# A change to a kernel

A Trainium2 kernel in raw Bass for eight cores. Each change is traced through the code before it is run; then its result is given, and at the end why.

## The inputs

From the reference program:

~~~python
D_MODEL = 1024
BATCH = 2
SEQ = 8192
DEPTH = 1
POOL_WIDTH = D_MODEL // 2
POOL_WINDOWS = (2, 4, 8, 16)
N_POOL_GROUPS = len(POOL_WINDOWS)
POOL_GROUP = POOL_WIDTH // N_POOL_GROUPS
ATTN_WIDTH = D_MODEL // 2
N_HEADS = 4
HEAD_DIM = ATTN_WIDTH // (2 * N_HEADS)
V_DIM = 2 * HEAD_DIM
Q_BLOCK = 128
N_BRANCHES = 2
D_FF = 4 * D_MODEL
IN_WIDTH = POOL_WIDTH + 2 * ATTN_WIDTH + N_HEADS * V_DIM + N_BRANCHES * D_MODEL
EPS = 1e-6
def setup_inputs(seed: int = 0) -> dict:
    key = jax.random.key(seed)
    ks = jax.random.split(key, 20)
    f32 = jnp.float32
    nrm = lambda k, shape, s: (jax.random.normal(k, shape, f32) * s).astype(f32)
    return {
        "x": nrm(ks[0], (BATCH, SEQ, D_MODEL), 1.0),
        "norm1_g": 1.0 + nrm(ks[1], (DEPTH, D_MODEL), 0.05),
        "w_in": nrm(ks[2], (DEPTH, D_MODEL, IN_WIDTH), D_MODEL ** -0.5),
        "gate_b": nrm(ks[3], (DEPTH, N_BRANCHES * D_MODEL), 0.02),
        "pool_w": nrm(ks[4], (DEPTH, N_POOL_GROUPS, POOL_GROUP, POOL_GROUP), POOL_GROUP ** -0.5),
        "pool_scale": 1.0 + nrm(ks[5], (DEPTH, POOL_WIDTH), 0.05),
        "q_norm_g": 1.0 + nrm(ks[6], (DEPTH, HEAD_DIM), 0.05),
        "k_norm_g": 1.0 + nrm(ks[7], (DEPTH, HEAD_DIM), 0.05),
        "lambda_q1": nrm(ks[8], (DEPTH, HEAD_DIM), 0.1),
        "lambda_k1": nrm(ks[9], (DEPTH, HEAD_DIM), 0.1),
        "lambda_q2": nrm(ks[10], (DEPTH, HEAD_DIM), 0.1),
        "lambda_k2": nrm(ks[11], (DEPTH, HEAD_DIM), 0.1),
        "subln_g": 1.0 + nrm(ks[12], (DEPTH, V_DIM), 0.05),
        "w_branch_a": nrm(ks[13], (DEPTH, POOL_WIDTH, D_MODEL), POOL_WIDTH ** -0.5),
        "w_branch_b": nrm(ks[14], (DEPTH, N_HEADS * V_DIM, D_MODEL), (N_HEADS * V_DIM) ** -0.5),
        "w_out": nrm(ks[15], (DEPTH, D_MODEL, D_MODEL), D_MODEL ** -0.5),
        "norm2_g": 1.0 + nrm(ks[16], (DEPTH, D_MODEL), 0.05),
        "w_ff1": nrm(ks[17], (DEPTH, D_MODEL, D_FF), D_MODEL ** -0.5),
        "w_ff2": nrm(ks[18], (DEPTH, D_FF, D_MODEL), D_FF ** -0.5),
    }
~~~

## The kernel

This version passes the check below. Parts that the changes do not touch are left out, as marked.

~~~python
import math
from contextlib import ExitStack
import numpy as np
import concourse.bass as bass
import concourse.mybir as mybir
from concourse.bass_utils import run_bass_kernel_spmd
from concourse.alu_op_type import AluOpType as ALU
F32 = mybir.dt.float32
BF16 = mybir.dt.bfloat16
U8 = mybir.dt.uint8
AF = mybir.ActivationFunctionType
D = 1024
SEQ = 8192
NCORES = 8
SCALE = 0.125
EPS = 1e-6
SLOPES = [2.0 ** (-8.0 * (h + 1) / 4) for h in range(4)]
LAMBDA_INIT = 0.8 - 0.6 * math.exp(-0.3 * 0)
POOL_W = (2, 4, 8, 16)
NEG = -30000.0
NG = 16
NDIST = 16
def bcol(d, r, h):
    return (d * 4 + r) * 4 + h
ENGS = ("sync", "act", "pool", "dve", "pe")
class Tok:
    __slots__ = ("name", "w", "r", "dead")
    def __init__(self, name=""):
        self.name = name
        self.w = None
        self.r = {}
        self.dead = False
class Mem:
    def __init__(self):
        self.regs = []
    def tok(self, off, n, name=""):
        new = Tok(name)
        keep = []
        for lo, hi, o in self.regs:
            if lo < off + n and off < hi:
                o.dead = True
                for ins in ([o.w] if o.w is not None else []) + list(o.r.values()):
                    cur = new.r.get(ins.stream)
                    if cur is None or cur.idx < ins.idx:
                        new.r[ins.stream] = ins
                if not (off <= lo and hi <= off + n):
                    keep.append((lo, hi, o))
            else:
                keep.append((lo, hi, o))
        keep.append((off, off + n, new))
        self.regs = keep
        return new
class Ins:
    __slots__ = ("eng", "fn", "waits", "stream", "idx", "signal")
    def __init__(self, eng, fn, stream):
        self.eng = eng
        self.fn = fn
        self.waits = []
        self.stream = stream
        self.idx = None
        self.signal = False
class Prog:
    def __init__(self):
        self.q = {e: [] for e in ENGS}
        self.streams = {}
        self.waited = {e: {} for e in ENGS}
        self.pending = {e: [] for e in ENGS}
    def barrier(self):
        lasts = [st[-1] for st in self.streams.values() if st]
        for e in ENGS:
            self.pending[e] = list(lasts)
    def emit(self, eng, fn, reads=(), writes=(), stream=None):
        is_dma = stream is not None
        sname = stream if is_dma else eng
        ins = Ins(eng, fn, sname)
        st = self.streams.setdefault(sname, [])
        ins.idx = len(st)
        deps = []
        for t in list(reads) + list(writes):
            assert not t.dead, t.name
        for t in reads:
            if t.w is not None:
                deps.append(t.w)
        for t in writes:
            if t.w is not None:
                deps.append(t.w)
            deps.extend(t.r.values())
        if self.pending[eng]:
            deps.extend(self.pending[eng])
            self.pending[eng] = []
        wd = self.waited[eng]
        need = {}
        for d in deps:
            if (not is_dma) and eng == "pe" and d.stream == "pe":
                continue
            if d.stream not in ENGS:
                d = self.streams[d.stream][-1]
            if wd.get(d.stream, -1) >= d.idx:
                continue
            if need.get(d.stream) is None or need[d.stream].idx < d.idx:
                need[d.stream] = d
        for sn, d in need.items():
            d.signal = True
            wd[sn] = d.idx
            ins.waits.append(d)
        st.append(ins)
        for t in reads:
            t.r[sname] = ins
        for t in writes:
            t.w = ins
            t.r = {}
        self.q[eng].append(ins)
        return ins
    def finalize(self, nc, sems, final_waits):
        val = {}
        for sname, st in self.streams.items():
# ... lines 117 to 126 left out
        def run(eng):
            e = engobj[eng]
            for ins in self.q[eng]:
                for d in ins.waits:
                    e.wait_ge(sems[d.stream], val[id(d)])
                r = ins.fn(e)
                if ins.signal:
                    r.then_inc(sems[ins.stream], 16 if ins.stream not in ENGS else 1)
            for d in final_waits.get(eng, ()):
                e.wait_ge(sems[d.stream], val[id(d)])
        return run
def I(name, *a, **k):
    return lambda e: getattr(e, name)(*a, **k)
class Alloc:
    def __init__(self, ranges):
        self.ranges = [[lo, hi] for lo, hi in ranges]
    def get(self, n):
        n = (n + 63) // 64 * 64
        for r in self.ranges:
            if r[1] - r[0] >= n:
                o = r[0]
                r[0] += n
                return o
        raise RuntimeError(f"arena OOM for {n}: {self.ranges}")
SCRATCH = 8192
ARENA_BYTES = 212736 + 16384 - SCRATCH
GB = 8256
VS = 130
def build_nc():
    nc = bass.Bass("TRN2", target_bir_lowering=False, dynamic_dma_scratch_size=SCRATCH)
    def din(name, shape):
        return nc.dram_tensor(name, shape, F32, kind="ExternalInput").ap()
    xkv = din("xkv", [SEQ, D])
    xhalo = din("xhalo", [256, D])
    biastab = din("biastab", [128, NDIST * 16])
    corr = din("corr", [128, 64])
    w_in = din("w_in", [D, 4096])
    gate_b = din("gate_b", [128, 16])
    pool_w = din("pool_w", [512, 128])
    pool_scale = din("pool_scale", [128, 4])
    g1c = din("g1c", [128, 8])
    g1b = din("g1b", [128, D])
    g2b = din("g2b", [128, D])
    gq = din("gq", [128, 1])
    gk = din("gk", [128, 1])
    lam = din("lam", [128, 256])
    subg = din("subg", [128, 1])
    w_a = din("w_a", [512, D])
    w_b = din("w_b", [512, D])
    w_o = din("w_o", [D, D])
    w_1 = din("w_1", [D, 4096])
    w_2 = din("w_2", [4096, D])
    cst = din("cst", [128, 3 * 128])
    out = nc.dram_tensor("out", [2048, D], F32, kind="ExternalOutput").ap()
    x1s = nc.dram_tensor("x1s", [2048, D], F32, kind="Internal").ap()
    def dbf(name, shape):
        return nc.dram_tensor(name, shape, BF16, kind="Internal").ap()
# ... lines 184 to 186 left out
    P = Prog()
    M = Mem()
    es = ExitStack()
    with es:
        arena = es.enter_context(nc.sbuf_tensor("arena", [128, ARENA_BYTES], U8))
        psum = es.enter_context(nc.psum_tensor("psum", [128, 4096], F32))
        stream_names = list(ENGS) + ["ld_c0", "ld_c1", "ld_cp", "ldx0", "ldx1", "ldx2", "lws0", "lws1", "lws2",
                                     "pc0", "pc1", "pc2", "pc3", "lw0", "lw1", "lw2", "ldn0", "ldn1", "ldr0", "ldr1",
                                     "sx0", "sx1", "sx2", "sx3", "ldo0", "ldo1", "so0", "so1", "ld_g2"] + [f"lf{i}" for i in range(8)]
        sems = {n: es.enter_context(nc.semaphore(n)) for n in stream_names}
        block = es.enter_context(nc.Block())
        def view(off, shape, dt):
            esz = 4 if dt == F32 else 2
            n = 1
            for d_ in shape:
                n *= d_
            v = arena[:, off:off + n * esz].bitcast(dt)
            if len(shape) == 2:
                return v.rearrange("p (a b) -> p a b", b=shape[1])
            if len(shape) == 1:
                return v
            return v.rearrange("p (a b c) -> p a b c", b=shape[1], c=shape[2])
        def bank(i):
            return psum[:, 512 * i:512 * (i + 1)]
        tb = [Tok(f"bank{i}") for i in range(8)]
        rr = [0]
        def nb():
            i = rr[0]
            rr[0] = (i + 1) % 8
            return i
# ... lines 217 to 219 left out
        o_bias = A0.get(NDIST * 16 * 4)
        KV0 = A0.get(NG * GB)
        Q0 = A0.get(16384)
        T0 = A0.get(0)
        ident = view(o_ident, [128], BF16)
        blk64 = view(o_blk, [128], BF16)
        tri = view(o_tri, [128], BF16)
        small = view(o_small, [128], F32)
        biasv = view(o_bias, [NDIST * 16], F32)
        R = [KV0 + 4 * GB * i for i in range(4)]
        t_const = Tok("const"); t_small = Tok("small"); t_bias = Tok("bias"); t_tri = Tok("tri")
        t_g1c = Tok("g1c"); t_lamc = Tok("lamc"); t_subg = Tok("subg")
        for i, o_, t_ in ((0, o_ident, t_const), (2, o_blk, t_const), (1, o_tri, t_tri)):
            P.emit("pool", I("dma_start", out=view(o_, [128], BF16), in_=cst[:, 128 * i:128 * (i + 1)]),
                   writes=[t_], stream="ld_cp")
        P.emit("sync", I("dma_start", out=small[:, 28:36], in_=g1c), writes=[t_g1c], stream="ld_c0")
        KTg = [view(KV0 + g * GB, [4, 512], BF16) for g in range(NG)]
        Vg = [view(KV0 + g * GB + 4096, [4, 4 * VS], BF16) for g in range(NG)]
        QT = [view(Q0 + 4096 * s, [4, 512], BF16) for s in range(4)]
        t_KT = [None] * NG
        t_V = [None] * NG
        t_Q = [M.tok(Q0 + 4096 * s, 4096, f"Q{s}") for s in range(4)]
        o_wm = [T0, T0 + 8192, T0 + 16384]
        o_hT = [T0 + 24576, T0 + 32768]
        o_xs = [T0 + 40960 + 4096 * i for i in range(3)]
        o_hb = [T0 + 53248, T0 + 55296]
        o_sq = [T0 + 57344, T0 + 58368]
        o_lnr = [T0 + 59392, T0 + 61440]
        o_hTh = T0 + 63488
        wv, wk, wq = [view(o, [8, 512], BF16) for o in o_wm]
        t_wm = [M.tok(o, 8192, "wm") for o in o_wm]
        xs = [view(o, [1024], F32) for o in o_xs]; t_xs = [M.tok(o, 4096, "xs") for o in o_xs]
        hbs = [view(o, [1024], BF16) for o in o_hb]; t_hb = [M.tok(o, 2048, "hb") for o in o_hb]
        hTs = [view(o, [8, 512], BF16) for o in o_hT]
        t_hTa = [M.tok(o, 8192, "hTa") for o in o_hT]
        t_hT = [[Tok("hT") for _ in range(4)] for _ in range(2)]
        sqs = [view(o, [512], BF16) for o in o_sq]; t_sq = [M.tok(o, 1024, "sq") for o in o_sq]
        lnr = [view(o, [512], F32) for o in o_lnr]; t_lnr = [M.tok(o, 2048, "lnr") for o in o_lnr]
        hTh = view(o_hTh, [8, 256], BF16); t_hTh = M.tok(o_hTh, 4096, "hTh")
        t_sc = [Tok(f"sc{i}") for i in range(8)]
        t_ro = [Tok(f"ro{i}") for i in range(16)]
        ssi = [0]
        blkctr = [0]
        def norm_stats(src, t_src, junk, t_junk, dstcol, t_dst):
            c = ssi[0] % 8
            ssi[0] += 1
            ss = small[:, 8 + c:9 + c]
            P.emit("act", I("activation", out=junk, in_=src, func=AF.Square, accum_out=ss),
                   reads=[t_src], writes=[t_junk, t_sc[c]])
            lnv = small[:, dstcol:dstcol + 1] if dstcol is not None else small[:, 16 + c:17 + c]
            t_l = t_dst if dstcol is not None else t_sc[c]
            wl = [t_l] if t_l is t_sc[c] else [t_l]
            P.emit("act", I("activation", out=lnv, in_=ss, func=AF.Ln, scale=1.0 / D, bias=EPS),
                   reads=[t_sc[c]], writes=wl)
            P.emit("act", I("activation", out=lnv, in_=lnv, func=AF.Exp, scale=-0.5),
                   reads=[t_l], writes=wl)
            return lnv, t_l
        def norm_B(hb, t_hb_, dst, t_dst, bi):
            bkb = bank(bi).bitcast(BF16)
            for kc in range(8):
                P.emit("pe", I("transpose", out=bkb[:, kc * 128:(kc + 1) * 128],
                               in_=hb[:, kc * 128:(kc + 1) * 128], identity=ident),
                       reads=[t_hb_, t_const], writes=[tb[bi]])
            src = bkb.rearrange("p (k t) -> p k t", t=128)
            P.emit("dve", I("tensor_copy", out=dst, in_=src), reads=[tb[bi]], writes=t_dst)
        def sched_AB(Apieces, NA, NB_, a_at, b_at):
            for i, a in enumerate(Apieces):
                a()
                for k in range(len(NB_)):
                    if b_at[k] == i:
                        NB_[k]()
                for k in range(len(NA)):
                    if a_at[k] == i:
                        NA[k]()
        def norm_pieces(srcs):
            NA, NB_ = [], []
            for (src, dst, t_dst, own) in srcs:
                st = {}
                def pa(src=src, own=own, st=st):
                    x_ = blkctr[0] % 3
                    k = blkctr[0] % 2
                    blkctr[0] += 1
                    st["k"] = k
                    P.emit("sync", I("dma_start", out=xs[x_], in_=src), writes=[t_xs[x_]], stream=f"ldx{x_}")
                    lnv, t_l = norm_stats(xs[x_], t_xs[x_], hbs[k], t_hb[k],
                                          36 + own if own is not None else None, t_ro[own] if own is not None else None)
                    P.emit("dve", I("tensor_scalar", out=hbs[k], in0=xs[x_], scalar1=lnv, scalar2=None, op0=ALU.mult),
                           reads=[t_xs[x_], t_l], writes=[t_hb[k]])
                def pb(dst=dst, t_dst=t_dst, st=st):
                    norm_B(hbs[st["k"]], t_hb[st["k"]], dst, t_dst, nb())
                NA.append(pa)
                NB_.append(pb)
            return NA, NB_
        def group_srcs(g):
            hs = g % 2
            return [(xkv[(g * 4 + r) * 128:(g * 4 + r + 1) * 128, :], hTs[hs][:, :, r * 128:(r + 1) * 128],
                     [t_hT[hs][r]], g if r == 0 else None) for r in range(4)]
        qk_ctr = [0]
        pend = []
        def flush_pend(keep):
            while len(pend) > keep:
                pend.pop(0)()
        def proj_pieces(g):
            hs = g % 2
            hT = hTs[hs]
            th = t_hT[hs]
            t_KT[g] = M.tok(KV0 + g * GB, 4096, f"KT{g}")
            if t_V[g] is None:
                t_V[g] = M.tok(KV0 + g * GB + 4096, 4 * 4 * VS * 2, f"V{g}")
            def norm_tail(bi, gcol, dst, t_dst, srcv):
                sl = qk_ctr[0] % 2
                qk_ctr[0] += 1
                P.emit("act", I("activation", out=sqs[sl], in_=bank(bi), func=AF.Square),
                       reads=[tb[bi]], writes=[t_sq[sl]])
                def fin():
                    bj = nb()
                    P.emit("pe", I("matmul", bank(bj), lhsT=blk64, rhs=sqs[sl], start=True, stop=True),
                           reads=[t_const, t_sq[sl]], writes=[tb[bj]])
                    P.emit("act", I("activation", out=lnr[sl], in_=bank(bj), func=AF.Ln, scale=1.0 / 64, bias=EPS),
                           reads=[tb[bj]], writes=[t_lnr[sl]])
                    P.emit("act", I("activation", out=lnr[sl], in_=lnr[sl], func=AF.Exp, scale=-0.5),
                           reads=[t_lnr[sl]], writes=[t_lnr[sl]])
                    lv = lnr[sl] if srcv is bank else lnr[sl].rearrange("p (h t) -> p h t", t=128)
                    bv = bank(bi) if srcv is bank else bank(bi).rearrange("p (h t) -> p h t", t=128)
                    P.emit("dve", I("scalar_tensor_tensor", out=dst, in0=bv, scalar=small[:, gcol:gcol + 1], in1=lv,
                                    op0=ALU.mult, op1=ALU.mult),
                           reads=[tb[bi], t_lnr[sl], t_small], writes=[t_dst])
                pend.append(fin)
            def v_piece(r):
                def piece():
                    flush_pend(0)
                    bi = nb()
                    for kc in range(8):
                        P.emit("pe", I("matmul", bank(bi), lhsT=hT[:, kc, r * 128:(r + 1) * 128], rhs=wv[:, kc, :],
                                       start=(kc == 0), stop=(kc == 7)),
                               reads=[t_wm[0], th[r]], writes=[tb[bi]])
                    P.emit("dve", I("tensor_copy", out=Vg[g][:, r, :].rearrange("p (h e) -> p h e", e=VS)[:, :, 0:128],
                                    in_=bank(bi).rearrange("p (h e) -> p h e", e=128)),
                           reads=[tb[bi]], writes=[t_V[g]])
                return piece
            def k_piece(h):
                def piece():
                    bi = nb()
                    for kc in range(8):
                        P.emit("pe", I("matmul", bank(bi), lhsT=wk[:, kc, h * 128:(h + 1) * 128], rhs=hT[:, kc, :],
                                       start=(kc == 0), stop=(kc == 7)),
                               reads=[t_wm[1]] + th, writes=[tb[bi]])
                    flush_pend(0)
                    norm_tail(bi, 1, KTg[g][:, h, :], t_KT[g], bank)
                return piece
            def q_piece():
                bi = nb()
                for h in range(4):
                    for kc in range(8):
                        P.emit("pe", I("matmul", bank(bi)[:, h * 128:(h + 1) * 128], lhsT=wq[:, kc, h * 128:(h + 1) * 128],
                                       rhs=hT[:, kc, 0:128], start=(kc == 0), stop=(kc == 7)),
                               reads=[t_wm[2], th[0]], writes=[tb[bi]])
                flush_pend(0)
                norm_tail(bi, 0, QT[g // 4][:, :, (g % 4) * 128:(g % 4 + 1) * 128], t_Q[g // 4], None)
            return [v_piece(r) for r in range(4)] + [k_piece(h) for h in range(4)] + [q_piece]
        def ones_cols(g):
            if t_V[g] is None:
                t_V[g] = M.tok(KV0 + g * GB + 4096, 4 * 4 * VS * 2, f"V{g}")
            vv = view(KV0 + g * GB + 4096, [16, VS], BF16)
            P.emit("pool", I("memset", vv[:, :, 128:129], 1.0), writes=[t_V[g]])
        stg_off = [KV0 + 10 * GB, KV0 + 12 * GB, KV0 + 14 * GB]
        t_stg = [M.tok(o, 16384, "stg") for o in stg_off]
        stgv = [view(o, [8, 512], F32) for o in stg_off]
        def load_wm(i, c0):
            for hk in range(2):
                P.emit("sync", I("dma_start", out=stgv[i][:, hk * 4:hk * 4 + 4, :],
                                 in_=w_in[hk * 512:(hk + 1) * 512, c0:c0 + 512].rearrange("(k p) c -> p k c", p=128)),
                       writes=[t_stg[i]], stream=f"lws{i}")
        def conv_wm(i, w_, eng):
            for kc in range(8):
                sc = small[:, 28 + kc:29 + kc]
                if eng == "act":
                    P.emit("act", I("activation", out=w_[:, kc, :], in_=stgv[i][:, kc, :], func=AF.Copy, scale=sc),
                           reads=[t_stg[i], t_g1c], writes=[t_wm[i]])
                else:
                    P.emit(eng, I("tensor_scalar", out=w_[:, kc, :], in0=stgv[i][:, kc, :], scalar1=sc, scalar2=None, op0=ALU.mult),
                           reads=[t_stg[i], t_g1c], writes=[t_wm[i]])
        NA, NB_ = norm_pieces(group_srcs(0))
        NA[0](); NA[1]()
        load_wm(0, 1536)
        NB_[0]()
        NA[2](); NB_[1]()
        load_wm(1, 1024)
        conv_wm(0, wv, "dve")
        NA[3](); NB_[2]()
        load_wm(2, 512)
        NB_[3]()
        P.emit("sync", I("dma_start", out=small[:, 0:1], in_=gq), writes=[t_small], stream="ld_c1")
        P.emit("sync", I("dma_start", out=small[:, 1:2], in_=gk), writes=[t_small], stream="ld_c1")
        P.emit("sync", I("dma_start", out=small[:, 2:3], in_=subg), writes=[t_subg], stream="ld_c1")
        P.emit("sync", I("dma_start", out=small[:, 24:28], in_=pool_scale), writes=[t_small], stream="ld_c1")
        o_lam = T0 + 67584
        lamv = view(o_lam, [256], F32)
        t_lam = M.tok(o_lam, 1024, "lam")
        P.emit("sync", I("dma_start", out=lamv, in_=lam), writes=[t_lam], stream="ld_c1")
        P.emit("sync", I("dma_start", out=biasv, in_=biastab), writes=[t_bias], stream="ld_c1")
        conv_wm(1, wk, "act")
        conv_wm(2, wq, "pool")
        for g in range(NG):
            ones_cols(g)
        NH, NHB = norm_pieces([(xhalo[i * 128:(i + 1) * 128, :], hTh[:, :, i * 128:(i + 1) * 128], [t_hTh], None)
                               for i in range(2)])
        for g in range(NG):
            A = proj_pieces(g)
            if g + 1 < NG:
                NA, NB_ = norm_pieces(group_srcs(g + 1))
                sched_AB(A, NA, NB_, [0, 2, 4, 6], [2, 4, 6, 8])
            else:
                sched_AB(A, NH, NHB, [0, 2], [3, 5])
        flush_pend(0)
        P.emit("dve", I("scalar_tensor_tensor", out=lamv[:, 0:64], in0=lamv[:, 0:64], scalar=1.0, in1=lamv[:, 64:128],
                        op0=ALU.mult, op1=ALU.mult, accum_out=small[:, 4:5]),
               reads=[t_lam], writes=[t_lam, t_lamc])
        P.emit("dve", I("scalar_tensor_tensor", out=lamv[:, 128:192], in0=lamv[:, 128:192], scalar=1.0, in1=lamv[:, 192:256],
                        op0=ALU.mult, op1=ALU.mult, accum_out=small[:, 5:6]),
               reads=[t_lam, t_lamc], writes=[t_lam, t_lamc])
        P.emit("act", I("activation", out=small[:, 4:6], in_=small[:, 4:6], func=AF.Exp), reads=[t_lamc], writes=[t_lamc])
        P.emit("dve", I("tensor_tensor", out=small[:, 3:4], in0=small[:, 5:6], in1=small[:, 4:5], op=ALU.subtract),
               reads=[t_lamc], writes=[t_lamc])
        P.emit("dve", I("tensor_scalar", out=small[:, 3:4], in0=small[:, 3:4], scalar1=-LAMBDA_INIT, scalar2=None, op0=ALU.add),
               reads=[t_lamc], writes=[t_lamc])
        P.emit("dve", I("tensor_scalar", out=small[:, 2:3], in0=small[:, 2:3], scalar1=1.0 - LAMBDA_INIT, scalar2=None, op0=ALU.mult),
               reads=[t_subg], writes=[t_subg])
        t_pc = [Tok(f"pc{i}") for i in range(4)]
        def precast(dst, src, r0, r1, c0, c1, sc0, grp):
            P.emit("pool", I("dma_start", out=dst[r0:r1, c0:c1], in_=src[r0:r1, sc0:sc0 + (c1 - c0)]),
                   reads=[t_V[NG - 1]], writes=[t_pc[grp]], stream=f"pc{grp}")
        for r in range(0, 1024, 256):
            precast(wo_b, w_o, r, r + 256, 0, 1024, 0, 0)
# ... lines 454 to 465 left out
        for r in range(0, 4096, 256):
            precast(w2_b, w_2, r, r + 256, 0, 1024, 0, 3)
        o_onT = T0
        o_t = T0 + 16384; o_o = [T0 + 18432, T0 + 20480]; o_on = [T0 + 22528, T0 + 23552]
        o_Oev = [T0 + 24576, T0 + 28736]
        o_junk = T0 + 32896
        o_Qz = [T0 + 40960, T0 + 43008]
        NPT = 4
        o_PT = [T0 + 45056 + 2048 * i for i in range(NPT)]
        onT = view(o_onT, [4, 2048], BF16)
        t_onT = None
        tmp = view(o_t, [4, 128], F32)
        oo = [view(o, [4, 128], F32) for o in o_o]
        on = [view(o, [4, 128], BF16) for o in o_on]
        Oev = [view(o, [4, 2, 129], F32) for o in o_Oev]
        Oflat = [view(o, [1032], F32) for o in o_Oev]
        junk = view(o_junk, [128], F32)
        Qz = [view(o, [4, 256], BF16) for o in o_Qz]
        PT = [view(o, [1024], BF16) for o in o_PT]
        t_Qz = [M.tok(o, 2048, "Qz") for o in o_Qz]
        t_PT = [M.tok(o, 2048, "PT") for o in o_PT]
        t_onT = [M.tok(o_onT, 16384, "onTall")]
        t_onS = [Tok(f"onT{s}") for s in range(4)]
        t_t = M.tok(o_t, 2048, "t"); t_o = [M.tok(o, 2048, "o") for o in o_o]; t_on = [M.tok(o, 1024, "on") for o in o_on]
        t_Oev = [M.tok(o, 4128, "Oev") for o in o_Oev]
        t_junk = M.tok(o_junk, 512, "junk")
        t_rz = [Tok("rz") for _ in range(2)]; t_ssq = [Tok("ssq") for _ in range(2)]; t_rs = [Tok("rs") for _ in range(2)]
        for k in range(2):
            P.emit("dve", I("memset", Qz[k], 0.0), writes=[t_Qz[k]])
        def make_qz(idx, s, h):
            k = idx % 2
            for c in range(2):
                pr = slice(64 * c, 64 * c + 64)
                P.emit("dve", I("tensor_copy", out=Qz[k][pr, :, 128 * c:128 * c + 128],
                                in_=QT[s][pr, h, :].rearrange("p (i t) -> p i t", t=128)),
                       reads=[t_Q[s]], writes=[t_Qz[k]])
# ... lines 502 to 521 left out
        NT = len(tiles)
# ... lines 523 to 548 left out
        def emit_pv(tl):
            s, h, d, r, i0 = tl["s"], tl["h"], tl["d"], tl["r"], tl["i0"]
            pt = tl["pt"]
            last = tl.get("last", False)
            for i in range(i0, 4):
                g = 4 * s + i - d
                for c in range(2):
                    a = i * 2 + c
                    ob = bank(4 + a // 3)[:, 129 * (a % 3):129 * (a % 3) + 129]
                    P.emit("pe", I("matmul", ob, lhsT=PT[pt][:, a * 128:(a + 1) * 128], rhs=Vg[g][:, r, h * VS:h * VS + 129],
                                   start=(a in tl["st"]), stop=last, skip_group_check=True),
                           reads=[t_V[g], t_PT[pt]], writes=[tb[4 + a // 3]])
        def fin1(idx):
# ... lines 562 to 566 left out
            P.emit("dve", I("reciprocal", out=rz, in_=Oev[k][:, :, :, 128]), reads=[t_Oev[k]], writes=[t_rz[k]])
            P.emit("dve", I("tensor_scalar", out=rz[:, :, 1], in0=rz[:, :, 1], scalar1=small[:, 3:4], scalar2=None, op0=ALU.mult),
                   reads=[t_rz[k], t_lamc], writes=[t_rz[k]])
            for i in range(4):
                P.emit("dve", I("tensor_scalar", out=tmp[:, i, :], in0=Oev[k][:, i, 0, 0:128], scalar1=rz[:, i, 0:1],
                                scalar2=None, op0=ALU.mult), reads=[t_Oev[k], t_rz[k]], writes=[t_t])
            for i in range(4):
                P.emit("dve", I("scalar_tensor_tensor", out=oo[k][:, i, :], in0=Oev[k][:, i, 1, 0:128], scalar=rz[:, i, 1:2],
                                in1=tmp[:, i, :], op0=ALU.mult, op1=ALU.add), reads=[t_Oev[k], t_rz[k], t_t], writes=[t_o[k]])
            for i in range(4):
                P.emit("dve", I("scalar_tensor_tensor", out=junk, in0=oo[k][:, i, :], scalar=1.0, in1=oo[k][:, i, :],
                                op0=ALU.mult, op1=ALU.mult, accum_out=small[:, 72 + 4 * k + i:73 + 4 * k + i]),
                       reads=[t_o[k]], writes=[t_junk, t_ssq[k]])
        def fin2(idx):
            k = idx % 2
            rs = small[:, 80 + 4 * k:84 + 4 * k]
            P.emit("act", I("activation", out=rs, in_=small[:, 72 + 4 * k:76 + 4 * k], func=AF.Ln, scale=1.0 / 128, bias=EPS),
                   reads=[t_ssq[k]], writes=[t_rs[k]])
            P.emit("act", I("activation", out=rs, in_=rs, func=AF.Exp, scale=-0.5), reads=[t_rs[k]], writes=[t_rs[k]])
            for i in range(4):
                P.emit("dve", I("tensor_scalar", out=on[k][:, i, :], in0=oo[k][:, i, :], scalar1=rs[:, i:i + 1], scalar2=None,
                                op0=ALU.mult), reads=[t_o[k], t_rs[k]], writes=[t_on[k]])
        def fin3(idx, s, h):
            k = idx % 2
            b7 = bank(7).bitcast(BF16)
            for i in range(4):
                P.emit("pe", I("transpose", out=b7[:, i * 128:(i + 1) * 128], in_=on[k][:, i, :], identity=ident),
                       reads=[t_on[k], t_const], writes=[tb[7]])
            P.emit("dve", I("tensor_scalar", out=onT[:, h, s * 512:(s + 1) * 512], in0=b7[:, 0:512], scalar1=small[:, 2:3],
                            scalar2=None, op0=ALU.mult), reads=[tb[7], t_subg] + t_onT, writes=[t_onS[s]])
        o_wo = R[3]; o_wa = R[3] + 16384; o_wb = R[3] + 24576
        o_wg = R[2]
        o_wu = R[1]; o_wp = R[1] + 8192; o_g1b3 = R[1] + 9216; o_gb = o_g1b3 + 4096; o_corr = o_gb + 64
        wo = view(o_wo, [8, 1024], BF16); wa = view(o_wa, [4, 1024], BF16); wb = view(o_wb, [4, 1024], BF16)
        wg = view(o_wg, [8, 2048], BF16)
        wu = view(o_wu, [8, 512], BF16); wp = view(o_wp, [4, 128], BF16)
        g1b3 = view(o_g1b3, [1024], F32); gbv = view(o_gb, [16], F32); corrv = view(o_corr, [4, 16], F32)
        T = {}
        def load_p3a_group(grp):
            def go(name, off, n, dstv, srcap, nk):
                T[name] = M.tok(off, n, name)
                for k2 in range(0, nk, 4):
                    P.emit("sync", I("dma_start", out=dstv[:, k2:k2 + 4, :],
                                     in_=srcap[k2 * 128:(k2 + 4) * 128, :].rearrange("(k p) c -> p k c", p=128)),
                           reads=[t_pc[grp]], writes=[T[name]], stream=f"lw{grp}")
            if grp == 0:
                go("wo", o_wo, 16384, wo, wo_b, 8)
                go("wa", o_wa, 8192, wa, wa_b, 4)
                go("wb", o_wb, 8192, wb, wb_b, 4)
            elif grp == 1:
                go("wg", o_wg, 32768, wg, wg_b, 8)
# ... lines 618 to 642 left out
        hbc = [0]
        def lazy(name, off, n):
            if name not in T:
                T[name] = M.tok(off, n, name)
            return T[name]
        def p3a_norm(s, bankf):
            d = s % 2
            NA, NB_ = [], []
            for blk in range(4):
                st = {}
                def pa(blk=blk, st=st):
                    k = hbc[0] % 2
                    hbc[0] += 1
                    st["k"] = k
                    g = 4 * s + blk
                    tx = lazy(f"xn{k}", o_xn[k], 4096)
                    th_ = lazy(f"hb3{k}", o_hb3[k], 2048)
                    P.emit("sync", I("dma_start", out=xn[k], in_=xkv[g * 512:g * 512 + 128, :]), writes=[tx], stream=f"ldn{k}")
                    P.emit("dve", I("scalar_tensor_tensor", out=hb3[k], in0=xn[k], scalar=small[:, 36 + g:37 + g], in1=g1b3,
                                    op0=ALU.mult, op1=ALU.mult), reads=[tx, T["g1b"], t_ro[g]], writes=[th_])
                def pb(blk=blk, st=st):
                    k = st["k"]
                    t_h = lazy(f"hT3{d}", o_hT3[d], 8192)
                    norm_B(hb3[k], T[f"hb3{k}"], hT3s[d][:, :, blk * 128:(blk + 1) * 128], [t_h], bankf())
# ... lines 667 to 669 left out
        LAG = 2
        sched = []
        hooks = {}
        def at(i, fn):
            hooks.setdefault(i, []).append(fn)
        starts = [i for i, t_ in enumerate(tiles) if t_.get("first")]
# ... lines 676 to 691 left out
        for _ in range(LAG):
# ... lines 693 to 699 left out
        LASTIDX = len(order) - 1
# ... lines 701 to 706 left out
        def load_w1(q):
            t_w1[q] = M.tok(o_w1[q], 16384, f"w1{q}")
            for hk in range(2):
                P.emit("sync", I("dma_start", out=w1[q][:, hk * 4:hk * 4 + 4, :],
                                 in_=w1_b[hk * 512:(hk + 1) * 512, q * 1024:(q + 1) * 1024].rearrange("(k p) c -> p k c", p=128)),
                       reads=[t_pc[3]], writes=[t_w1[q]], stream=f"lf{q}")
        def load_w2(q):
            t_w2[q] = M.tok(o_w2[q], 16384, f"w2{q}")
            for hk in range(2):
                P.emit("sync", I("dma_start", out=w2[q][:, hk * 4:hk * 4 + 4, :],
                                 in_=w2_b[q * 1024 + hk * 512:q * 1024 + (hk + 1) * 512, :].rearrange("(k p) c -> p k c", p=128)),
                       reads=[t_pc[3]], writes=[t_w2[q]], stream=f"lf{4 + q}")
        def halo_u():
            T["uh"] = M.tok(o_uh, 4096, "uh")
            for g in range(4):
                bi = nb()
                for kc in range(8):
                    P.emit("pe", I("matmul", bank(bi)[:, 0:256], lhsT=wu[:, kc, g * 128:(g + 1) * 128], rhs=hTh[:, kc, :],
                                   start=(kc == 0), stop=(kc == 7)),
                           reads=[T["wu"], t_hTh], writes=[tb[bi]])
                P.emit("act", I("activation", out=uh[:, g, :], in_=bank(bi)[:, 0:256], func=AF.Copy),
                       reads=[tb[bi]], writes=[T["uh"]])
        def p3a_comp(s):
# ... lines 730 to 768 left out
            def pool2():
                for g in range(4):
                    bi = nb()
                    P.emit("pe", I("matmul", bank(bi), lhsT=wp[:, g, :], rhs=pooled[:, g, :], start=True, stop=True),
                           reads=[T["wp"], t_pooled], writes=[tb[bi]])
                    P.emit("act", I("activation", out=mixed[:, g, :], in_=bank(bi), func=AF.Copy, scale=small[:, 24 + g:25 + g]),
                           reads=[tb[bi], t_small], writes=[t_mixed])
# ... lines 776 to 789 left out
            def br_piece(fo_):
                def piece():
                    b_ya, b_yb = nb(), nb()
                    for g in range(4):
                        P.emit("pe", I("matmul", bank(b_ya), lhsT=wa[:, g, fo_ * 128:(fo_ + 1) * 128],
                                       rhs=mixed[:, g, :], start=(g == 0), stop=(g == 3)),
                               reads=[T["wa"], t_mixed], writes=[tb[b_ya]])
                    for h in range(4):
                        P.emit("pe", I("matmul", bank(b_yb), lhsT=wb[:, h, fo_ * 128:(fo_ + 1) * 128],
                                       rhs=onT[:, h, s * 512:(s + 1) * 512], start=(h == 0), stop=(h == 3)),
                               reads=[T["wb"], t_onS[s]] + t_onT, writes=[tb[b_yb]])
                    tm = fo_ % 2
                    g0i = (fo_ % 2) * 2
                    P.emit("dve", I("tensor_tensor", out=tmpm[tm], in0=bank(b_ya), in1=gts[g0i], op=ALU.mult),
                           reads=[tb[b_ya], t_gt[g0i]], writes=[t_tm[tm]])
                    P.emit("dve", I("tensor_tensor", out=gts[g0i + 1], in0=bank(b_yb), in1=gts[g0i + 1], op=ALU.mult),
                           reads=[tb[b_yb], t_gt[g0i + 1]], writes=[t_gt[g0i + 1]])
                    P.emit("pool", I("tensor_tensor", out=merged[:, fo_, :], in0=tmpm[tm], in1=gts[g0i + 1], op=ALU.add),
                           reads=[t_tm[tm], t_gt[g0i + 1]], writes=[t_merged])
                return piece
            def out_piece(blk):
                def piece():
                    k = blk % 2
                    txr = lazy(f"xr{k}", o_xr[k], 4096)
                    g = 4 * s + blk
                    P.emit("sync", I("dma_start", out=xr[k], in_=xkv[g * 512:g * 512 + 128, :]), writes=[txr], stream=f"ldr{k}")
                    for half in range(2):
                        bi = nb()
# ... lines 818 to 844 left out
        def p3b_norm(n, s):
            d = n % 2
            NA, NB_ = [], []
            for blk in range(4):
                st = {}
                def pa(blk=blk, st=st):
                    k = hbc[0] % 2
                    hbc[0] += 1
                    st["k"] = k
                    r0 = s * 512 + blk * 128
                    P.emit("sync", I("dma_start", out=xn[k], in_=x1s[r0:r0 + 128, :]),
                           reads=[t_x1d[s][blk]], writes=[T[f"xn{k}"]], stream=f"ldn{k}")
                    lnv, t_l = norm_stats(xn[k], T[f"xn{k}"], hb3[k], T[f"hb3{k}"], None, None)
                    P.emit("dve", I("scalar_tensor_tensor", out=hb3[k], in0=xn[k], scalar=lnv, in1=g2bv, op0=ALU.mult, op1=ALU.mult),
                           reads=[T[f"xn{k}"], t_l, T["g2"]], writes=[T[f"hb3{k}"]])
                def pb(blk=blk, st=st):
                    k = st["k"]
                    t_h = lazy(f"h2T{d}", o_h2T[d], 8192)
                    norm_B(hb3[k], T[f"hb3{k}"], h2Ts[d][:, :, blk * 128:(blk + 1) * 128], [t_h], nb())
# ... lines 864 to 868 left out
        for s in (3, 2, 1, 0):
            p1, main, outs = p3a_comp(s)
            A = [p1]
            if s == 3:
                A = [p1, lambda: fin3(LASTIDX, 0, 3)]
# ... lines 874 to 877 left out
            if s > 0:
                NA, NB_ = p3a_norm(s - 1, nb)
# ... lines 880 to 884 left out
            else:
                NA, NB_ = p3b_norm(0, 3)
# ... lines 887 to 940 left out
        for n, s in enumerate((3, 2, 1, 0)):
            A = p3b_comp(n, s)
            if n + 1 < 4:
                NA, NB_ = p3b_norm(n + 1, 3 - n - 1)
# ... lines 945 to 950 left out
        def _(e):
            run("sync")
        @block.scalar
        def _(e):
            run("act")
        @block.gpsimd
        def _(e):
            run("pool")
        @block.vector
        def _(e):
            run("dve")
        @block.tensor
        def _(e):
            run("pe")
    return nc
def group_order(j):
    return [j] + [r for r in range(4) if r != j]
def core_rows(c):
    b, j = c // 4, c % 4
    return b, np.concatenate([np.arange(128) + 128 * (4 * m + j) for m in range(16)])
def make_bias(j):
    tab = np.zeros((128, NDIST * 16), np.float32)
    p = np.arange(128, dtype=np.float64)
    ordr = group_order(j)
    for d in range(NDIST):
        for r in range(4):
            for h in range(4):
                rel = 128 * (-4 * d + ordr[r] - j) + p - 64
                masked = d == 0 and ordr[r] > j
                tab[:, bcol(d, r, h)] = NEG if masked else SLOPES[h] * rel
    return tab
_NC_CACHE = {}
def kernel(x, norm1_g, w_in, gate_b, pool_w, pool_scale, q_norm_g, k_norm_g,
# ... lines 984 to 990 left out
    def cols(v, n):
        return np.ascontiguousarray(f(v).reshape(n, 128).T)
    ident = np.eye(128, dtype=np.float32)
    tri = (np.arange(128)[None, :] >= np.arange(128)[:, None]).astype(np.float32)
    blk = np.kron(np.eye(2, dtype=np.float32), np.ones((64, 64), np.float32))
    cst = np.ascontiguousarray(np.concatenate([ident, tri, blk], axis=1))
    lamrow = np.concatenate([f(lambda_q1)[0], f(lambda_k1)[0], f(lambda_q2)[0], f(lambda_k2)[0]])
    shared = {
        "w_in": f(w_in)[0], "gate_b": cols(f(gate_b)[0], 16), "pool_w": np.ascontiguousarray(f(pool_w)[0].reshape(512, 128)),
        "pool_scale": cols(f(pool_scale)[0], 4), "g1b": np.ascontiguousarray(np.tile(f(norm1_g)[0][None, :], (128, 1))),
        "g1c": cols(f(norm1_g)[0], 8),
        "g2b": np.ascontiguousarray(np.tile(f(norm2_g)[0][None, :], (128, 1))),
        "gq": np.ascontiguousarray(np.tile(f(q_norm_g)[0], 2)[:, None]),
        "gk": np.ascontiguousarray(np.tile(f(k_norm_g)[0], 2)[:, None]),
        "lam": np.ascontiguousarray(np.tile(lamrow[None, :], (128, 1))),
        "subg": np.ascontiguousarray(f(subln_g)[0][:, None]),
        "w_a": f(w_branch_a)[0], "w_b": f(w_branch_b)[0], "w_o": f(w_out)[0],
        "w_1": f(w_ff1)[0], "w_2": f(w_ff2)[0], "cst": cst,
    }
    in_maps = []
    for c in range(NCORES):
        b, j = c // 4, c % 4
        xb = x[b].reshape(NG, 4, 128, D)
        xkv = np.ascontiguousarray(xb[:, group_order(j)].reshape(SEQ, D))
        xhalo = np.zeros((16, 16, D), np.float32)
        for m in range(16):
            q0 = 128 * (4 * m + j)
            if q0 > 0:
                xhalo[m] = x[b, q0 - 16:q0]
        corr = np.ones((4, 16), np.float32)
        if j == 0:
            for g, w in enumerate(POOL_W):
# ... lines 1023 to 1028 left out
        m["corr"] = np.ascontiguousarray(np.tile(corr.reshape(1, 64), (128, 1)))
# ... lines 1030 to 1037 left out
~~~

## The check

Each version is built for the chip and then run in the instruction-level simulator with its race detector on. The run must end, and the outputs must be finite and agree with the reference within bounds. A version can fail by a data race, a semaphore race, a deadlock, NaN or inf, wrong values, a read of memory that it has not written, or a refusal by the build. The simulator fills memory that was never written with NaN and refuses most reads of bytes that still belong to an earlier tile.

## Change 1, to the kernel above

~~~diff
--- before.py
+++ after.py
@@ -170,7 +170,7 @@
     gq = din("gq", [128, 1])
     gk = din("gk", [128, 1])
     lam = din("lam", [128, 256])
-    subg = din("subg", [128, 1])
+    subg = din("subg", [128, 128])
     w_a = din("w_a", [512, D])
     w_b = din("w_b", [512, D])
     w_o = din("w_o", [D, D])
@@ -192,7 +192,7 @@
         psum = es.enter_context(nc.psum_tensor("psum", [128, 4096], F32))
         stream_names = list(ENGS) + ["ld_c0", "ld_c1", "ld_cp", "ldx0", "ldx1", "ldx2", "lws0", "lws1", "lws2",
                                      "pc0", "pc1", "pc2", "pc3", "lw0", "lw1", "lw2", "ldn0", "ldn1", "ldr0", "ldr1",
-                                     "sx0", "sx1", "sx2", "sx3", "ldo0", "ldo1", "so0", "so1", "ld_g2"] + [f"lf{i}" for i in range(8)]
+                                     "sx0", "sx1", "sx2", "sx3", "ldo0", "ldo1", "so0", "so1", "ld_g2", "ld_g1", "ld_sg"] + [f"lf{i}" for i in range(8)]
         sems = {n: es.enter_context(nc.semaphore(n)) for n in stream_names}
         block = es.enter_context(nc.Block())
         def view(off, shape, dt):
@@ -228,7 +228,7 @@
         biasv = view(o_bias, [NDIST * 16], F32)
         R = [KV0 + 4 * GB * i for i in range(4)]
         t_const = Tok("const"); t_small = Tok("small"); t_bias = Tok("bias"); t_tri = Tok("tri")
-        t_g1c = Tok("g1c"); t_lamc = Tok("lamc"); t_subg = Tok("subg")
+        t_g1c = Tok("g1c"); t_lamc = Tok("lamc")
         for i, o_, t_ in ((0, o_ident, t_const), (2, o_blk, t_const), (1, o_tri, t_tri)):
             P.emit("pool", I("dma_start", out=view(o_, [128], BF16), in_=cst[:, 128 * i:128 * (i + 1)]),
                    writes=[t_], stream="ld_cp")
@@ -293,9 +293,9 @@
                         NA[k]()
         def norm_pieces(srcs):
             NA, NB_ = [], []
-            for (src, dst, t_dst, own) in srcs:
+            for (src, dst, t_dst, own, gbv_) in srcs:
                 st = {}
-                def pa(src=src, own=own, st=st):
+                def pa(src=src, own=own, gbv_=gbv_, st=st):
                     x_ = blkctr[0] % 3
                     k = blkctr[0] % 2
                     blkctr[0] += 1
@@ -303,8 +303,12 @@
                     P.emit("sync", I("dma_start", out=xs[x_], in_=src), writes=[t_xs[x_]], stream=f"ldx{x_}")
                     lnv, t_l = norm_stats(xs[x_], t_xs[x_], hbs[k], t_hb[k],
                                           36 + own if own is not None else None, t_ro[own] if own is not None else None)
-                    P.emit("dve", I("tensor_scalar", out=hbs[k], in0=xs[x_], scalar1=lnv, scalar2=None, op0=ALU.mult),
-                           reads=[t_xs[x_], t_l], writes=[t_hb[k]])
+                    if gbv_ is None:
+                        P.emit("dve", I("tensor_scalar", out=hbs[k], in0=xs[x_], scalar1=lnv, scalar2=None, op0=ALU.mult),
+                               reads=[t_xs[x_], t_l], writes=[t_hb[k]])
+                    else:
+                        P.emit("dve", I("scalar_tensor_tensor", out=hbs[k], in0=xs[x_], scalar=lnv, in1=gbv_, op0=ALU.mult, op1=ALU.mult),
+                               reads=[t_xs[x_], t_l, t_g1h], writes=[t_hb[k]])
                 def pb(dst=dst, t_dst=t_dst, st=st):
                     norm_B(hbs[st["k"]], t_hb[st["k"]], dst, t_dst, nb())
                 NA.append(pa)
@@ -313,7 +317,7 @@
         def group_srcs(g):
             hs = g % 2
             return [(xkv[(g * 4 + r) * 128:(g * 4 + r + 1) * 128, :], hTs[hs][:, :, r * 128:(r + 1) * 128],
-                     [t_hT[hs][r]], g if r == 0 else None) for r in range(4)]
+                     [t_hT[hs][r]], g if r == 0 else None, None) for r in range(4)]
         qk_ctr = [0]
         pend = []
         def flush_pend(keep):
@@ -324,8 +328,8 @@
             hT = hTs[hs]
             th = t_hT[hs]
             t_KT[g] = M.tok(KV0 + g * GB, 4096, f"KT{g}")
-            if t_V[g] is None:
-                t_V[g] = M.tok(KV0 + g * GB + 4096, 4 * 4 * VS * 2, f"V{g}")
+            t_V[g] = M.tok(KV0 + g * GB + 4096, 4 * 4 * VS * 2, f"V{g}")
+            ones_cols(g)
             def norm_tail(bi, gcol, dst, t_dst, srcv):
                 sl = qk_ctr[0] % 2
                 qk_ctr[0] += 1
@@ -378,8 +382,6 @@
                 norm_tail(bi, 0, QT[g // 4][:, :, (g % 4) * 128:(g % 4 + 1) * 128], t_Q[g // 4], None)
             return [v_piece(r) for r in range(4)] + [k_piece(h) for h in range(4)] + [q_piece]
         def ones_cols(g):
-            if t_V[g] is None:
-                t_V[g] = M.tok(KV0 + g * GB + 4096, 4 * 4 * VS * 2, f"V{g}")
             vv = view(KV0 + g * GB + 4096, [16, VS], BF16)
             P.emit("pool", I("memset", vv[:, :, 128:129], 1.0), writes=[t_V[g]])
         stg_off = [KV0 + 10 * GB, KV0 + 12 * GB, KV0 + 14 * GB]
@@ -411,7 +413,6 @@
         NB_[3]()
         P.emit("sync", I("dma_start", out=small[:, 0:1], in_=gq), writes=[t_small], stream="ld_c1")
         P.emit("sync", I("dma_start", out=small[:, 1:2], in_=gk), writes=[t_small], stream="ld_c1")
-        P.emit("sync", I("dma_start", out=small[:, 2:3], in_=subg), writes=[t_subg], stream="ld_c1")
         P.emit("sync", I("dma_start", out=small[:, 24:28], in_=pool_scale), writes=[t_small], stream="ld_c1")
         o_lam = T0 + 67584
         lamv = view(o_lam, [256], F32)
@@ -420,17 +421,24 @@
         P.emit("sync", I("dma_start", out=biasv, in_=biastab), writes=[t_bias], stream="ld_c1")
         conv_wm(1, wk, "act")
         conv_wm(2, wq, "pool")
-        for g in range(NG):
-            ones_cols(g)
-        NH, NHB = norm_pieces([(xhalo[i * 128:(i + 1) * 128, :], hTh[:, :, i * 128:(i + 1) * 128], [t_hTh], None)
+        o_g1h = KV0 + 9 * GB
+        g1h = view(o_g1h, [1024], F32)
+        t_g1h = M.tok(o_g1h, 4096, "g1h")
+        P.emit("sync", I("dma_start", out=g1h, in_=g1b), writes=[t_g1h], stream="ld_g1")
+        NH, NHB = norm_pieces([(xhalo[i * 128:(i + 1) * 128, :], hTh[:, :, i * 128:(i + 1) * 128], [t_hTh], None, g1h)
                                for i in range(2)])
         for g in range(NG):
             A = proj_pieces(g)
             if g + 1 < NG:
                 NA, NB_ = norm_pieces(group_srcs(g + 1))
-                sched_AB(A, NA, NB_, [0, 2, 4, 6], [2, 4, 6, 8])
+                if g == 2 or g == 3:
+                    NA = NA + [NH[g - 2]]; NB_ = NB_ + [NHB[g - 2]]
+                    sched_AB(A, NA, NB_, [0, 2, 4, 6, 7], [2, 4, 6, 7, 8])
+                else:
+                    sched_AB(A, NA, NB_, [0, 2, 4, 6], [2, 4, 6, 8])
             else:
-                sched_AB(A, NH, NHB, [0, 2], [3, 5])
+                for a in A:
+                    a()
         flush_pend(0)
         P.emit("dve", I("scalar_tensor_tensor", out=lamv[:, 0:64], in0=lamv[:, 0:64], scalar=1.0, in1=lamv[:, 64:128],
                         op0=ALU.mult, op1=ALU.mult, accum_out=small[:, 4:5]),
@@ -443,7 +451,11 @@
                reads=[t_lamc], writes=[t_lamc])
         P.emit("dve", I("tensor_scalar", out=small[:, 3:4], in0=small[:, 3:4], scalar1=-LAMBDA_INIT, scalar2=None, op0=ALU.add),
                reads=[t_lamc], writes=[t_lamc])
-        P.emit("dve", I("tensor_scalar", out=small[:, 2:3], in0=small[:, 2:3], scalar1=1.0 - LAMBDA_INIT, scalar2=None, op0=ALU.mult),
+        o_subg = T0 + 33408
+        subgv = view(o_subg, [128], F32)
+        t_subg = M.tok(o_subg, 512, "subg")
+        P.emit("sync", I("dma_start", out=subgv, in_=subg), writes=[t_subg], stream="ld_sg")
+        P.emit("dve", I("tensor_scalar", out=subgv, in0=subgv, scalar1=1.0 - LAMBDA_INIT, scalar2=None, op0=ALU.mult),
                reads=[t_subg], writes=[t_subg])
         t_pc = [Tok(f"pc{i}") for i in range(4)]
         def precast(dst, src, r0, r1, c0, c1, sc0, grp):
@@ -584,16 +596,16 @@
                    reads=[t_ssq[k]], writes=[t_rs[k]])
             P.emit("act", I("activation", out=rs, in_=rs, func=AF.Exp, scale=-0.5), reads=[t_rs[k]], writes=[t_rs[k]])
             for i in range(4):
-                P.emit("dve", I("tensor_scalar", out=on[k][:, i, :], in0=oo[k][:, i, :], scalar1=rs[:, i:i + 1], scalar2=None,
-                                op0=ALU.mult), reads=[t_o[k], t_rs[k]], writes=[t_on[k]])
+                P.emit("dve", I("scalar_tensor_tensor", out=on[k][:, i, :], in0=oo[k][:, i, :], scalar=rs[:, i:i + 1], in1=subgv,
+                                op0=ALU.mult, op1=ALU.mult), reads=[t_o[k], t_rs[k], t_subg], writes=[t_on[k]])
         def fin3(idx, s, h):
             k = idx % 2
             b7 = bank(7).bitcast(BF16)
             for i in range(4):
                 P.emit("pe", I("transpose", out=b7[:, i * 128:(i + 1) * 128], in_=on[k][:, i, :], identity=ident),
                        reads=[t_on[k], t_const], writes=[tb[7]])
-            P.emit("dve", I("tensor_scalar", out=onT[:, h, s * 512:(s + 1) * 512], in0=b7[:, 0:512], scalar1=small[:, 2:3],
-                            scalar2=None, op0=ALU.mult), reads=[tb[7], t_subg] + t_onT, writes=[t_onS[s]])
+            P.emit("dve", I("tensor_copy", out=onT[:, h, s * 512:(s + 1) * 512], in_=b7[:, 0:512]),
+                   reads=[tb[7]] + t_onT, writes=[t_onS[s]])
         o_wo = R[3]; o_wa = R[3] + 16384; o_wb = R[3] + 24576
         o_wg = R[2]
         o_wu = R[1]; o_wp = R[1] + 8192; o_g1b3 = R[1] + 9216; o_gb = o_g1b3 + 4096; o_corr = o_gb + 64
@@ -1003,7 +1015,7 @@
         "gq": np.ascontiguousarray(np.tile(f(q_norm_g)[0], 2)[:, None]),
         "gk": np.ascontiguousarray(np.tile(f(k_norm_g)[0], 2)[:, None]),
         "lam": np.ascontiguousarray(np.tile(lamrow[None, :], (128, 1))),
-        "subg": np.ascontiguousarray(f(subln_g)[0][:, None]),
+        "subg": np.ascontiguousarray(np.tile(f(subln_g)[0][None, :], (128, 1))),
         "w_a": f(w_branch_a)[0], "w_b": f(w_branch_b)[0], "w_o": f(w_out)[0],
         "w_1": f(w_ff1)[0], "w_2": f(w_ff2)[0], "cst": cst,
     }
~~~

### Trace

1. The diff, hunk by hunk.
 - `subg` input becomes [128, 128]; the host tiles `subln_g` as rows.
 - Streams `ld_g1` and `ld_sg` are added, one semaphore each.
 - `t_subg` as a plain `Tok` is dropped.
 - `norm_pieces` takes a fifth field; the halo branch becomes a `scalar_tensor_tensor` with `g1h`, reading `t_g1h`.
 - `group_srcs` passes None.
 - `proj_pieces(g)` creates `t_V[g]` itself and calls `ones_cols(g)`; the up-front loop over all groups goes.
 - The `subg` load into `small[:, 2:3]` is removed.
 - `g1h` is put at `KV0 + 9 * GB`, 4096 bytes, loaded by sync.
 - Halo pieces move from g = 15 to g = 2 and 3.
 - `subgv` is put at `T0 + 33408`, 512 bytes, loaded on `ld_sg`, scaled by DVE.
 - `fin2` multiplies by `subgv`; `fin3` becomes a plain copy out of bank 7.

2. Names and streams. `ones_cols` is defined after `proj_pieces`, but the first call, `proj_pieces(0)`, runs after both definitions. `t_g1h` and `g1h` are bound before `NH[0]` runs. The list now holds 5 engine, 32 DMA and 8 `lf` names, 45 in all, against the 256 semaphores on the core, of which some are reserved.

3. Does `g1h` collide with weight staging? Staging begins at `KV0 + 10 * GB` = KV0+82560. `g1h` covers KV0+74304 to KV0+78400, exactly KT9. Group 8 ends at KV0+74304. `NH[1]` reads it at g = 3, and `M.tok(KV0 + 9 * GB, 4096, "KT9")` comes at g = 9, copying the DMA writer and the DVE readers into the new token. The first K write of group 9 is thereby ordered after the halo reads. Disjoint in time, by token.

4. Ones columns. For g = 0, the pool memset writes column 128 of each of 16 rows of 130; `v_piece(0)` writes columns 0:128 on DVE under the same token, so it waits on pool. PV later waits on DVE's last copy, which follows that wait. For g = 10, `M.tok` for KT10 overlaps `stg0` (82560 to 98944) only partly from the staging side, so the dead entry stays in `regs` and V10 still inherits the `dve` readers. For g = 15, V15 starts at KV0+127936. `stg2` ends at 14*8256+16384 = 131968, past that start, and its pool readers are inherited. The memset is therefore ordered behind the conversions.

5. Halo schedule. At g = 2, `NA` has five entries at [0, 2, 4, 6, 7] and `NB_` at [2, 4, 6, 7, 8]; `A` has nine pieces, indices 0 to 8. The run is A0 NA0; A2 NB0 NA1; A4 NB1 NA2; A6 NB2 NA3; A7 NB3 NA4; A8 NB4. At most one `hbs` slot is pending, and each B follows its A. g = 3 is the same. g = 14 uses the ordinary four, and g = 15 runs its pieces alone. The halo output at T0+63488 to T0+67584 is above PT's end, T0+53248. In the new DVE operation in0 and in1 are fp32 in SBUF, the scalar is [128, 1] and both inputs span partitions from 0, so no quadrant mismatch arises.

6. Does applying g1 to the halo count twice? `halo_u` multiplies `hTh` by `wu` with no scale, and `p3a_norm` applies `g1b3` to the main rows. The printed lines make the new halo consistent with the main path. The loading lines for `wu` are left out, so no more can be settled.

7. The `subln_g` algebra. Before, row e of the transposed head output was scaled by entry e. Now column e of `on` is scaled by entry e before the transpose. These are the same product apart from bf16 rounding. Column 2 of `small` has no remaining printed reader.

8. Who owns the bytes of `subgv`? `o_junk` runs from T0+32896 to T0+33408, so `subgv` abuts it, and Qz starts at T0+40960. In the projection phase, however, `o_hT[1] = T0 + 32768` with 8192 bytes covers T0+32768 to T0+40960. `subgv` sits at byte 640 of `hTs[1]`: at 1024 bytes per kc, it covers kc 0 columns 320 to 511 and kc 1 columns 0 to 63.

9. Is the DMA into those bytes ordered after the last use of `hTs[1]`? `t_subg = M.tok(o_subg, 512, "subg")` inherits from whatever `Mem` has registered there, which is `t_hTa[1]`. The real accesses do not name `t_hTa`. `group_srcs` passes `[t_hT[hs][r]]` and the matmuls read `th = t_hT[hs]`; those come from `t_hT = [[Tok("hT") ...]]` and never enter `M`. Thus `t_hTa[1]` has `w = None` and an empty `r`, and `t_subg.r` is empty as well.

10. Waits of the new DMA. `P.emit("sync", ... writes=[t_subg], stream="ld_sg")` finds no `w` and no `r`. `barrier()` is not called in the printed lines between projection and this emit, and a `pending` set left earlier would have been consumed by the x loads. The instruction carries no wait at all.

11. What might hold it on the sync queue? The preceding sync instruction is the x load of group 15, r = 3, emitted during g = 14. With 62 main blocks plus the two halo blocks and one more before it, this is load number 65 counting from 0, slot 65 % 3 = 2. It waits for the users of load 62, which is group 15's r = 0 block: its Square on ACT and its scaling on DVE. Neither wait covers any later work on r = 3.

12. Work still to come on the same bytes: load 65 must land and be normalised, PE must transpose it, and DVE's `tensor_copy` must write `hTs[1][:, :, 384:512]`, which includes kc 0 columns 384 to 511. Then group 15, hs = 15 % 2 = 1, runs: V matmuls read r slices, four K pieces read all of `hT[:, kc, :]`. The `ld_sg` DMA is free to write from the moment load 65 is issued. Nothing orders it with that DVE write or with those PE reads. No later wait repairs this: the DVE multiply waits on `ld_sg`, but that comes behind the copy in DVE's stream.

13. Contrast with the neighbours there. `junk` and `Oev` also lie over old hT bytes, but their writers follow attention matmuls, which PE completes after the projection matmuls; the Trainium skill's TensorE page states that MATMULs start and complete in program order. The DMA has no such chain. If it lands early, the DVE copy also overwrites part of `subgv`; if late, K and V of group 15 read gains as activations.

14. Weighing. Steps 2 to 7 close. The hidden phase-3 offsets could matter to `subgv` too, but are not needed. The unordered write in steps 9 to 12 is present on every schedule, and the race detector should meet it before any output is compared; wrong values are its second face. The forecast is a data race on `hTs[1]` between the `ld_sg` DMA and DVE or PE.

Verdict before the run: it fails with a data race (chance of passing: 4 in 100).

### Result

The version failed with a data race.

~~~text
RaceCondition: Single-core race (core 0)
WRITE(arena) without proper synchronization with prior op WRITE(arena) that updates ld_sg to 16, but this WRITE only waited on ld_sg >= 0. The prior op is SDMA packets on HWDGE queue of SP (qSPDynamicHW) engines 0,1,2,3,4,5,6,7,8,9,10,11,12,13,14,15 (#79 on engine 0).
Prior Instruction I-319 :  SP DMACopy out=[dt.float32@arena_set+46048:[[55232, 128], [1, 128]]] in=[dt.float32@subg_set:[[128, 128], [1, 128]]] queue=qSPDynamicHW mode=Copy oob_is_err=True cce_op=AluOpType.bypass single_packet=False ant_dge_precooked=True  update:S[ld_sg]+=16
Current Instruction I-5331 : DVE TensorCopy out=[dt.bfloat16@arena_set+91776:[[110464, 128], [512, 8], [1, 128]]] in=[dt.bfloat16@psum_set+5120:[[8192, 128], [1, 1024]]] 
~~~

## Trying a fix

Steps 9 to 12 found it: I-319 is the unguarded `ld_sg` load at T0+33408; I-5331 copies into `hTs[1]`, here group 15's r = 0 slice. A repair can order the load behind the untracked `t_hT[1]` users; naming those tokens does, without moving `subgv`.

~~~diff
--- before.py
+++ after.py
@@ -455,5 +455,5 @@
         subgv = view(o_subg, [128], F32)
         t_subg = M.tok(o_subg, 512, "subg")
-        P.emit("sync", I("dma_start", out=subgv, in_=subg), writes=[t_subg], stream="ld_sg")
+        P.emit("sync", I("dma_start", out=subgv, in_=subg), writes=[t_subg] + t_hT[1], stream="ld_sg")
         P.emit("dve", I("tensor_scalar", out=subgv, in0=subgv, scalar1=1.0 - LAMBDA_INIT, scalar2=None, op0=ALU.mult),
                reads=[t_subg], writes=[t_subg])
~~~

The load gains waits on the DVE copies into all four slices of `hTs[1]` and on their last PE readers, group 15's projections. Those need only sync loads emitted earlier, so no wait cycle appears, and no bytes or semaphores are added. The remaining risk is that left-out phase-3 offsets claim T0+33408 to T0+33920 while `subgv` is live, which would trip the dead-token assert or bring wrong values. Chance of passing: 85 in 100.

The patched version passed the check.

The reported race is gone and the check passes; the patched version was not run on a chip. The patch cures the fault: the load waits for DVE's copies and PE's last reads. It gives up the load's overlap with group 15's projections. It was tested with the whole change, so each other hunk remains unproven alone. `t_junk` and both `t_Oev` tokens still inherit nothing through the unused `t_hTa` tokens. Their first writes could name the `t_hT` lists of the bytes they cover: `t_hT[1]` for `junk`, `t_hT[0]` for `Oev[0]`, and both for `Oev[1]`, which spans the boundary at T0+32768.

## Why change 1 failed

Apart from `barrier()`, which no printed line calls, dependencies in this code follow only tokens named in `reads` and `writes` or inherited through `Mem.tok`. Before the change, `subg` went to `small[:, 2:3]`, outside these bytes. A chip would be exposed to harm: the Trainium skill's overview says engines synchronise only through semaphores, so gains or activations may be overwritten.

The trace in hindsight. The forecast was right. Steps 9 to 12 decided it, by the real cause.

Step 2 is false: "32 DMA and 8 `lf` names, 45 in all"; the list has 31 other DMA names, so 44.

Step 12 listed only the r = 3 copy of group 15 as the write still to come. The reported copy is an r = 0 slice, which load 65's waits also leave uncovered.

The runs settle that the load was unordered with a write of `hTs[1]` and that the patched version passes; no run tests the PE pairs alone. Step 6 rested partly on left-out loading lines, and step 13's account of `Oev` on writers in the left-out part of `fin1`.

To carry over. When a change puts a DMA destination over scratch reused from an earlier phase, check that the tokens named by the earlier reads and writes are the ones registered for those bytes, and list the waits the DMA inherits.
